# A change to a kernel

A Trainium2 kernel in raw Bass. Each change is traced through the code before it is run; then its result is given, and at the end why.

## The inputs

From the reference program:

~~~python
D_MODEL = 1024
BATCH = 1
SEQ = 512
DEPTH = 1
CHUNK = 64
Q_BLOCK = 128
CONV_DIM = D_MODEL // 2
CONV_WIDTH = 3
N_HEADS = 8
NOPE_DIM = 64
ROPE_DIM = 32
V_DIM = 64
Q_LORA = 384
KV_LORA = 256
ROPE_THETA = 10000.0
D_FF = 2816
PLE_DIM = 256
EPS = 1e-6
QK_DIM = NOPE_DIM + ROPE_DIM
SPLIT_SIZES = (CONV_DIM, CONV_DIM, CONV_DIM, Q_LORA, KV_LORA, ROPE_DIM, D_MODEL, D_MODEL)
N_IN = CONV_DIM * 3 + Q_LORA + KV_LORA + ROPE_DIM + 2 * D_MODEL
DEPTH_2 = 2
N_MIXERS = 3
EXPAND = 2
D_INNER = EXPAND * D_MODEL
GLA_HEADS = 4
GLA_DK = D_MODEL // GLA_HEADS
GLA_DV = D_INNER // GLA_HEADS
GLA_RANK = 16
GLA_GATE_NORM = 16.0
GLA_CHUNK = 64
DSA_HEADS = 16
DSA_HEAD_DIM = D_INNER // DSA_HEADS
IDX_HEADS = 8
IDX_DIM = 64
TOPK_MAX = 256
ATTN_SCALE = DSA_HEAD_DIM ** -0.5
INDEX_SCALE = (IDX_HEADS ** -0.5) * (IDX_DIM ** -0.5)
CONV_WIDTH_2 = 31
ROPE_THETA_2 = 500000.0
DSA_ROT_DIM = DSA_HEAD_DIM // 4
IDX_ROT_DIM = IDX_DIM // 4
ALPHA = (2 * DEPTH_2) ** 0.25
NORM_EPS = 1e-5
def setup_inputs(seed=0):
    out = dict(first_inputs(seed))
    for name, value in second_inputs(seed + 1).items():
        if name != "x":
            out[name + "_2"] = value
    return out
def setup_inputs(seed=0):
    import zlib
    import numpy as np
    out = dict(_drawn_inputs(seed))
    spreads = {}
    factors = {'g_q_lat': 8.0,
     'g_kv_lat': 7.359,
     'b_ffn_conv': 7.149,
     'gla_b_a_2': 7.194,
     'gla_gn_g_2': 8.0}
    for name, (base, spread) in spreads.items():
        noise = np.random.default_rng([zlib.crc32(name.encode()), seed]).standard_normal(out[name].shape)
        drawn = base * np.exp(spread * noise) if base else spread * noise
        out[name] = __import__('jax').numpy.asarray(drawn.astype(out[name].dtype))
    for name, factor in factors.items():
        out[name] = (out[name] * factor).astype(out[name].dtype)
    return out
~~~

## The kernel

This version passes the check below. Parts that the changes do not touch are left out, as marked.

~~~python
import numpy as np
from contextlib import ExitStack
import concourse.bass as bass
from concourse import mybir
F32 = mybir.dt.float32
F32R = mybir.dt.float32r
I32 = mybir.dt.int32
U32 = mybir.dt.uint32
ACT = mybir.ActivationFunctionType
ALU = mybir.AluOpType
P = 128
T = 512
QT = T // P
D = 1024
KD = D // P
# ... lines 16 to 20 left out
JF = DFF // P
# ... lines 22 to 27 left out
GH, GDK, GDV, GRANK = 4, 256, 512, 16
GATE_NORM = 16.0
CHUNK = 64
# ... lines 31 to 53 left out
SLOTS = 2
# ... lines 55 to 72 left out
GLA_BLOCKS = (GDV // P - 1,) + tuple(range(GDV // P - 1))
# ... lines 74 to 125 left out
class Steps:
    def __init__(self, sem, names, n=1):
        self.sem, self.names, self.n = sem, names, n
# ... lines 129 to 132 left out
    def at(self, name, i=0):
        return i * self.per + (self.credit + self.names.index(name) + 1)
    def done(self, ins, name):
# ... lines 136 to 147 stand in the diff
        def sb(name, shape, dt):
            return ctx.enter_context(nc.sbuf_tensor(name, shape, dt))
# ... lines 150 to 152 left out
        w_hi = sb("w_hi", [P, SLOTS, 8, P], F32R)
        w_lo = sb("w_lo", [P, SLOTS, 8, P], F32R)
# ... lines 155 to 159 left out
        ebuf = eb[:, 0:8, :]
        fbuf = eb[:, 8:16, :]
        r2 = sb("r2", [P, 32 * T], F32R)
        fx = sb("fx", [P, 12, T], F32)
# ... lines 164 to 167 left out
        st = sb("st", [P, 64], F32)
        ps = [ctx.enter_context(nc.psum_tensor(f"bank{b}", [P, T], F32)) for b in range(8)]
        def const(name):
            width = dict(CONST_COLS)[name]
            return cst[:, C0[name]:C0[name] + width]
        def gcol(name, i):
            return gain[:, bass.ds(G0[name] + i, 1)]
        ident, ones = const("ident"), const("ones")[:, 0:P]
        rs, acc, sq = fx[:, 0, :], fx[:, 1, :], fx[:, 2, :]
        def pair(at, n, x=r2):
# ... lines 178 to 199 left out
        at_hi, at_lo = pair(16, 3)
        ga_hi, ga_lo = pair(22, 5)
# ... lines 202 to 217 left out
        INDEX_BANKS = (0, 1, 3, 4, 5, 6)
# ... lines 219 to 232 left out
        krows = (slice(64, 128), slice(0, 64))
        rrows = (slice(0, 32), slice(64, 96))
        orows = (slice(0, 64), slice(64, 128))
        rs_square, conv_a, conv_c, conv_y, conv_b = fx[:, 2, :], fx[:, 1, :], fx[:, 9, :], fx[:, 10, :], fx[:, 11, :]
# ... lines 237 to 242 stand in the diff
            return fx[:, 3 if hh else 10, :]
        landed = [sem(f"landed{r}") for r in range(RAW)]
# ... lines 245 to 256 left out
        S = {}
# ... lines 258 to 260 left out
        M8 = range(KD)
# ... lines 262 to 299 left out
        def res_pairs(first, later):
            return [x for m in range(0, KD, 2) for x in [f"{a}{m + n}" for n in range(2) for a in first] + [f"{later}{m}", f"{later}{m + 1}"]]
        stage("res2", 1, ["e4", "sqrt", "e5", "hi0", "e6", "e7", "hi1", "k0", "k1"] + res_pairs(["hi"], "k")[4:],
              ["rs"] + res_pairs(["sc", "h"], "lo"), ["e4", "sum", "e5", "root", "e6"])
        stage("ple1", 1, ["g0", "g1", "sq0", "g2", "sq1", "g3", "sq2", "sq3"] + [f"{a}{m}" for m in range(4, KD) for a in ("g", "sq")],
              ["e0", "e1", "e2", "v1", "e3", "v2", "v3"] + [f"{a}{m}" for m in range(4, KD - 1) for a in "ev"] + [f"e{KD - 1}"], [])
        stage("res3", 1, ["sqrt"] + res_pairs(["hi"], "t"), ["rs"] + res_pairs(["sc", "h"], "lo"), ["sum", "root"])
        QK = ["q0", "q1", "k0", "k1"]
# ... lines 308 to 356 stand in the diff
            OUT, Y = [f"o{b}" for b in GLA_BLOCKS], [f"y{m}" for m in M8 if m % 2 == 0]
            gla_pe += gla_names(p, *OUT, "osum")
            if first:
                gla_pe += gla_names(n, "A0") + gla_names(p, *Y) + gla_names(n, "A1")
            elif inner:
                gla_pe += gla_names(n, "A0") + gla_names(p, *Y[:4 if n < GH - 1 else 2]) + gla_names(n, "A1")
# ... lines 363 to 390 left out
        for g, (n, first, end, tiles) in enumerate(index_groups()):
# ... lines 392 to 441 left out
        def _(sp):
# ... lines 443 to 468 left out
            def load_index_keys(r):
                keys, weights = U0["idx"] + 2, U0["idx"] + 5
                blocks = raw[:, r, :].rearrange("p (k n) -> p k n", n=P)
                sp.dma_start(blocks[:, :, ID:ID + IH], ins["weights"][weights].rearrange("p (k n) -> p k n", n=P)[:, :, 0:IH]).then_inc(wi_in, 16)
                sp.wait_ge(wi_in, 16)
                sp.dma_start(blocks[:, :, 0:ID], ins["weights"][keys].rearrange("p (k n) -> p k n", n=P)[:, :, 0:ID]).then_inc(landed[r], 16)
# ... lines 475 to 545 left out
        def _(pool):
# ... lines 547 to 551 left out
            def split_half(u, r):
# ... lines 553 to 556 left out
                pool.tensor_scalar(hi, raw[:, r, 0:4 * P], 1.0, 0.0, ALU.mult, ALU.add).then_inc(half_hi, 1)
                pool.wait_ge(half_hi, n)
                pool.tensor_tensor(lo, raw[:, r, 0:4 * P], hi.bitcast(F32), ALU.subtract).then_inc(half_ready, 1)
            def split(u, r, free, w=8 * P, at=0):
# ... lines 561 to 566 left out
                pool.tensor_scalar(hi, raw[:, r, at:w], 1.0, 0.0, ALU.mult, ALU.add).then_inc(hi_ready, 1)
                pool.wait_ge(hi_ready, u + 1)
                pool.tensor_tensor(lo, raw[:, r, at:w], hi.bitcast(F32), ALU.subtract).then_inc(split_ready, 1)
# ... lines 570 to 588 left out
        def _(pe):
            def split_mm(o, ah, al, bh, bl, start, stop, skip=False):
                pe.matmul(o, ah, bh, start=start, stop=False, skip_group_check=skip)
                pe.matmul(o, ah, bl, start=False, stop=False, skip_group_check=skip)
                return pe.matmul(o, al, bh, start=False, stop=stop, skip_group_check=skip)
            def blocks(o, s, kbs, xh, xl, stop=True, start=True):
# ... lines 595 to 598 left out
            def unit(u, parity, bank, xh=op_hi, xl=op_lo):
                pe.wait_ge(split_ready, u + 1)
                blocks(ps[bank][:, :], parity, [(k, k) for k in range(8)], xh, xl).then_inc(unit_done, 1)
# ... lines 602 to 641 left out
            blocks(ps[5][:, :], 0, [(k, k) for k in range(6, KD)], op_hi, op_lo, start=False).then_inc(unit_done, 1)
# ... lines 643 to 651 left out
            blocks(ps[6][:, :], 1, [(k, k) for k in range(6, KD)], op_hi, op_lo, start=False).then_inc(unit_done, 1)
# ... lines 653 to 692 left out
            def mla_key(n):
# ... lines 694 to 696 left out
                blocks(ps[0][:, :], attn_unit(f"h{n}") % 2, [(3 + k, k) for k in range(2)], kvn_hi, kvn_lo).then_inc(unit_done, 1)
# ... lines 698 to 783 left out
            def mix_out(u, s, m):
                pe.wait_ge(split_ready, u + 1)
                blocks(ps[4 * m + 2][:, :], s, [(k, k) for k in range(4)], ya_hi, ya_lo)
                blocks(ps[4 * m + 3][:, :], s, [(4 + k, k) for k in range(4)], ob_hi, ob_lo).then_inc(unit_done, 1)
# ... lines 788 to 816 left out
            blocks(ps[0][:, :], u % 2, late, mix_hi, mix_lo, start=False).then_inc(unit_done, 1)
            blocks(ps[1][:, :], (u + 1) % 2, early[4:] + late, mix_hi, mix_lo, start=False).then_inc(unit_done, 1)
# ... lines 819 to 879 left out
            blocks(ps[4][:, :], u % 2, [(k, k) for k in range(6, KD)], op_hi, op_lo, start=False).then_inc(unit_done, 1)
# ... lines 881 to 908 left out
                pe.wait_ge(up_d.sem, up_d.at("lo", HJ - 2))
# ... lines 910 to 925 left out
                                        pe.wait_ge(up_d.sem, up_d.at("lo", HJ - 1))
# ... lines 927 to 943 left out
                                    pe.wait_ge(up_d.sem, up_d.at("lo", HJ - 1))
# ... lines 945 to 1001 left out
            blocks(ps[4][:, :], (u + 3) % 2, [(k, k) for k in range(KD - 2, KD)], op_hi, op_lo, start=False).then_inc(unit_done, 1)
            res_blockwise(u + 1, res3_a, res3_d, False, range(3, 4))
            pe.wait_ge(d.sem, d.at("w_hi"))
            for m in range(KD):
                if m >= 4:
                    pe.wait_ge(d.sem, d.at(f"mn{m - 4}"))
                mm = pe.matmul(ps[4 + (m + 1) % 4][:, :], w_hi[0:rank_rows, (u + 5) % 2, m], ga_hi[0:rank_rows, 0], start=True, stop=True)
                if m < KD - 1:
# ... lines 1010 to 1019 stand in the diff
                if p == 0:
                    pe.wait_ge(gla_d.sem, gla_d.at(f"mn{4 + (3, 0, 1, 2).index(b)}"))
                    bank = 4 + (b + 2) % 4
                else:
                    bank = b
                    if p < GH - 1:
                        pe.wait_ge(a.sem, a.at(f"{('k0', 'q1', 'k1', 'q0')[b]}c_{p + 1}"))
# ... lines 1027 to 1032 left out
            def gla_values(c, p):
                u = gla_unit(f"v{c}_{p}")
                pe.wait_ge(split_ready, u + 1)
                for t in range(QT):
                    if c == 0:
                        if p:
                            pe.wait_ge(a.sem, a.at(f"{('k0', 'q1', 'k1', 'q0')[t]}c_{p}"))
                        else:
                            pe.wait_ge(gla_d.sem, gla_d.at(QK[t]))
# ... lines 1042 to 1052 left out
            def gla_query_key(x, p):
                b = ("k0", "q1", "k1", "q0").index(x)
                if p == 1 and x == "q0":
                    pe.wait_ge(a.sem, a.at("z1_0"))
                elif p == 1:
                    pe.wait_ge(d.sem, d.at(f"vl{b}_0"))
                elif b < 3:
                    pe.wait_ge(d.sem, d.at(f"y{5 + b}_{p - 2}"))
# ... lines 1061 to 1093 stand in the diff
                pe.wait_ge(d.sem, d.at(f"on3_{p}"))
                z.done(full_sum(7), f"osum_{p}")
            def gla_project(p, first=0, end=KD):
# ... lines 1097 to 1100 left out
                for m in range(first, end):
# ... lines 1102 to 1106 left out
                    bank = (7, 0, 1, 2)[m % 4]
# ... lines 1108 to 1111 left out
                    elif m < 4:
                        if p < GH - 1:
                            pe.wait_ge(d.sem, d.at(f"vl{bank}_{p + 1}"))
                        else:
                            pe.wait_ge(d.sem, d.at(f"y{m + 4}_{p - 1}"))
                    else:
                        pe.wait_ge(yd.sem, yd.at(f"y{m - 4}{name}"))
                        if p == GH - 2:
                            pe.wait_ge(a.sem, a.at(f"osqrt_{p + 1}" if bank == 7 else f"z{bank}_{p + 1}"))
# ... lines 1121 to 1260 left out
            blocks(ps[2][:, :], (u + 6) % 2, [(k, k) for k in range(KD)], x2_hi, x2_lo).then_inc(unit_done, 1)
# ... lines 1262 to 1339 left out
            def dsa_out(pair, c, first=0, end=8):
# ... lines 1341 to 1343 left out
                for b in range(first, end):
                    m, k = b // 4, 4 * c + b % 4
                    bank = (0, 3)[pair % 2] + m
# ... lines 1347 to 1414 left out
        def _(act):
            def hi(steps, name, o, i_):
                steps.done(act.activation(o, i_, ACT.Copy), name)
# ... lines 1418 to 1449 left out
            act.wait_ge(z.sem, z.at("sum"))
# ... lines 1451 to 1482 left out
            def mla_query_in(n):
                if n >= NH:
                    return
                act.wait_ge(z.sem, z.at(f"q_{n}"))
# ... lines 1487 to 1607 left out
            act.wait_ge(z.sem, z.at("sum"))
# ... lines 1609 to 1625 left out
            for half in (0, 1):
                name = f"up{half}"
                a, d, z = enter(act, "act", name)
                def ffn_block(i, banks):
                    for n, x in enumerate("gv"):
# ... lines 1631 to 1634 left out
                        a.done(act.activation(fx[:, 5 + n, :], ps[banks + n][:, :], ACT.Identity, bias=gcol("b_ffn_conv", blk),
                                              scale=gcol("conv_ffn_w", blk + 4 * JF)), f"{x}0")
# ... lines 1637 to 1676 left out
            def res_root(bank):
                act.wait_ge(z.sem, z.at("sum"))
# ... lines 1679 to 1736 left out
            for m in M8:
# ... lines 1738 to 1741 left out
                a.done(act.activation(ebuf[:, m], ps[4 + (m + 1) % 4][:, :], ACT.Abs, bias=gcol("gla_b_a_2", m)), f"ab{m}")
            for some in (range(2), range(2, KD)):
                for m in some:
                    act.wait_ge(a.sem, a.at(f"ab{m}"))
                    a.done(act.activation(ebuf[:, m], ebuf[:, m], ACT.Exp, scale=-1.0), f"ex{m}")
# ... lines 1747 to 1755 stand in the diff
            def gla_copy_out(n, p):
                if p >= GH:
# ... lines 1758 to 1764 stand in the diff
                if p == 0:
                    act.wait_ge(d.sem, d.at("g5_0"))
                else:
# ... lines 1768 to 1813 stand in the diff
                act.wait_ge(unit_done, gla_unit(f"v3_{p}") + 1)
                if p:
                    act.wait_ge(z.sem, z.at(f"o{GLA_BLOCKS[-1]}_{p - 1}"))
# ... lines 1817 to 1826 stand in the diff
                    if n >= 2:
                        act.wait_ge(d.sem, d.at(f"oacc{GLA_BLOCKS[n - 2]}_{p}"))
# ... lines 1829 to 1832 left out
            def gla_gated_high(b, p):
                act.wait_ge(d.sem, d.at(f"oz{b}_{p}"))
                if p == GH - 1:
                    act.wait_ge(z.sem, z.at(f"o{GLA_BLOCKS[-1]}_{p}"))
# ... lines 1837 to 1861 stand in the diff
                if first:
# ... lines 1863 to 1886 stand in the diff
                gla_gated_high(0, p)
# ... lines 1888 to 1891 left out
                gla_gated_high(1, p)
# ... lines 1893 to 1909 stand in the diff
                    if m % 4 < 3:
# ... lines 1911 to 1913 left out
                    hi(a, f"e{m}", ebuf[:, m, :], ps[m % 3][:, :])
# ... lines 1915 to 1975 left out
            for b in range(5):
# ... lines 1977 to 1980 left out
                bank = ps[INDEX_BANKS[b]]
# ... lines 1982 to 2075 left out
        def _(dve):
            def lo(steps, name, o, src, high):
                steps.done(dve.tensor_tensor(o, src, high.bitcast(F32), ALU.subtract), name)
            def mul(steps, name, o, x, y):
                steps.done(dve.tensor_tensor(o, x, y, ALU.mult), name)
            def add(steps, name, o, x, y):
# ... lines 2082 to 2084 left out
            def sync(steps, name, i=0):
                dve.wait_ge(steps.sem, steps.at(name, i))
            def at(tile, i):
                return tile[:, bass.ds(i, 1), :].rearrange("p a t -> p (a t)")
# ... lines 2089 to 2482 left out
            for m in range(0, KD, 2):
                res_sum(m, ebuf, "g_ple_post", ps[5][:, :], last_tile, "t")
                res_sum(m + 1, ebuf, "g_ple_post", ps[5][:, :], last_tile, "t")
                res_low(m, last_tile)
                res_low(m + 1, last_tile)
# ... lines 2488 to 2494 stand in the diff
            s = gla_up_unit % SLOTS
            d.done(dve.tensor_copy(w_hi[32:64, s], w_lo[0:32, s]), "w_lo")
            d.done(dve.tensor_copy(w_hi[64:96, s], w_hi[0:32, s]), "w_hi")
            for m in M8:
                sync(a, f"ab{m}")
                d.done(dve.tensor_scalar(gate_low(m), ps[4 + (m + 1) % 4][:, :], gcol("gla_b_a_2", m), 0.0, ALU.add, ALU.min), f"mn{m}")
# ... lines 2501 to 2509 stand in the diff
                sync(gate_a, f"ln{m}")
                sync(gate_d, f"mn{m}")
                d.done(dve.tensor_tensor(ebuf[:, m], gate_low(m), ebuf[:, m], ALU.subtract), f"g{m}_0")
# ... lines 2513 to 2563 stand in the diff
            def gla_weights(p):
# ... lines 2565 to 2585 stand in the diff
                    if n:
                        sync(d, f"oacc{GLA_BLOCKS[n - 1]}_{p}")
                    accumulate(d, f"oacc{b}_{p}", n == 0, gsq(n))
            def gla_gated(b, p):
                sync(a, f"z{b}_{p}")
                sync(a, f"osq{b}_{p}")
                stt(d, f"on{b}_{p}", gla_tile(b), h[:, 4 + b], gcol("gla_gn_g_2", p * 4 + b), ps[4 + b][:, :], ALU.mult, ALU.mult)
# ... lines 2593 to 2603 left out
            def gla_add(m, p):
# ... lines 2605 to 2607 left out
                    dve.wait_ge(unit_done, gla_unit(f"y{m // 2}_{p}") + 1)
                add(d, f"y{m}_{p}", fbuf[:, m], fbuf[:, m], ps[(7, 0, 1, 2)[m % 4]][:, :])
# ... lines 2610 to 2652 stand in the diff
                    gla_gated(1, p)
                    gla_gated(2, p)
# ... lines 2655 to 2662 left out
                if not first:
                    gla_gated(2, p)
                gla_normalised(2, p)
                gla_gated_low(1, p)
                gla_gated_low(2, p)
                if first:
# ... lines 2669 to 2702 stand in the diff
                    gla_scans(0, n + 1)
                    gla_add(3, p)
# ... lines 2705 to 2896 left out
            def dsa_mask(q, n):
                sync(z, f"s{q}_{n}")
                bias = fx[:, 3 + q, 0:P * (q + 1)] if q else const("causal")[:, T - P:T]
# ... lines 2900 to 2959 left out
def weight_units(a):
# ... lines 2961 to 2963 left out
        at = 0
# ... lines 2965 to 2973 left out
        for at, c, n in pieces:
# ... lines 2975 to 3014 left out
        first = half * HJ
# ... lines 3016 to 3028 left out
    qk = GH * GDK
# ... lines 3030 to 3073 left out
def constants():
# ... lines 3075 to 3080 left out
    mla, causal = np.zeros((P, T), np.float32), np.zeros((P, T), np.float32)
# ... lines 3082 to 3087 left out
    def frequencies(theta, rot, period):
        half = rot // 2
        inv = (np.float32(1.0) / np.float32(theta) ** (np.arange(half, dtype=np.float32) * np.float32(2.0 / rot))).astype(np.float32)
# ... lines 3091 to 3121 left out
~~~

## The check

Each version is built for the chip and then run in the instruction-level simulator with its race detector on. The run must end, and the outputs must be finite and agree with the reference within bounds. A version can fail by a data race, a semaphore race, a deadlock, NaN or inf, wrong values, a read of memory that it has not written, or a refusal by the build. The simulator fills memory that was never written with NaN and refuses most reads of bytes that still belong to an earlier tile.

## Change 1, to the kernel above

~~~diff
--- before.py
+++ after.py
@@ -136,12 +136,10 @@
         assert self.names[self.next] == name, (self.names[self.next], name)
         self.next = (self.next + 1) % self.per
         ins.then_inc(self.sem, 1)
-def q_span(j):
-    start = sum(T - (P * m + CHUNK) for m in range(j))
-    return start, T - (P * j + CHUNK)
-GLA_BANK = [(5, 0), (6, 0), (6, q_span(1)[1]), (5, q_span(0)[1])]
+GLA_BANK = [(4, 0), (5, 0), (6, 0), (5, T - P)]
 GLA_PACK = [sum(T - P * m for m in range(j)) for j in range(QT)]
 GLA_AT = sum(T - P * m for m in range(QT))
+GLA_SET = T + GLA_AT
 def build(nc, ins, out):
     ctx = ExitStack()
     with ctx:
@@ -237,6 +235,20 @@
         GLA_ORDER = (0, 3, 1, 2)
         def gla_gated_out(p):
             return (go_hi, go_lo) if p < GH - 1 else (gv_hi, gv_lo)
+        def gla_gates(b):
+            return fx[:, 3 + b, :]
+        ga_spread = fx[:, 5:12, :].rearrange("p k t -> p (k t)")
+        def gla_key(b):
+            return ga_spread[:, b * GLA_SET:b * GLA_SET + T]
+        def gla_query(b):
+            return ga_spread[:, b * GLA_SET + T:(b + 1) * GLA_SET]
+        key_hi, key_lo = ga_hi[:, 0:2], ga_lo[:, 0:2]
+        query_hi, query_lo = [x[:, 2:5].rearrange("p k t -> p (k t)")[:, 0:GLA_AT] for x in (ga_hi, ga_lo)]
+        weight_hi, weight_lo = [x.rearrange("p k t -> p (k t)")[:, 0:GLA_AT] for x in (at_hi, at_lo)]
+        later_keys = const("reset")[:, 0:P]
+        def gla_product(j):
+            bank, c = GLA_BANK[j]
+            return ps[bank][:, c:c + T - j * P]
         def gla_tile(b):
             return h[:, 4 + b] if b == 3 else ps[4 + b][:, :]
         def dsa_query_tile(hh):
@@ -308,49 +320,44 @@
         rank_rows = 96
         gla_low_unit, gla_up_unit = U0["gla_a"] + 3, U0["gla_a"] + 5
         stage("gla_a", 1, ["ah0", "ah1"] + [f"ab{m}" for m in M8] + ["ex0", "ex1", "ln0", "ln1"] + [f"{a}{m}" for a in ("ex", "ln") for m in range(2, KD)],
-              ["zero_at", "al", "w_lo", "w_hi"] + [f"mn{m}" for m in M8] + QK, [f"a{m}" for m in range(KD - 1)])
+              ["later", "al", "w_lo", "w_hi"] + [f"mn{m}" for m in M8] + QK, [f"a{m}" for m in range(KD - 1)])
         def gla_names(p, *names):
             return [f"{x}_{p}" for x in names if 0 <= p < GH]
-        def gla_keys_act(b, p):
-            return gla_names(p, f"x{b}kt", f"h{b}kt", *[f"x{b}s{j}" for j in range(QT)])
-        def gla_queries_act(b, p):
-            return gla_names(p, f"h{b}ks", *[f"x{b}j{j}" for j in range(QT)])
+        def gla_decays_act(b, p):
+            return gla_names(p, *[f"x{b}k{j}" for j in range(QT)], *[f"x{b}q{j}" for j in range(QT)])
         def gla_scan_dve(b, p):
-            return gla_names(p, f"s64{b}", f"sgl{b}", f"ne{b}", f"po{b}")
+            return gla_names(p, f"sgl{b}", f"ne{b}", f"po{b}")
         def gla_queries_dve(b, p):
-            return gla_names(p, *[f"m{b}j{j}" for j in range(QT)])
+            return gla_names(p, *[f"m{b}q{j}" for j in range(1, QT)], f"l{b}q")
         def gla_gated(p):
             return gla_names(p, *[f"z{b}" for b in GLA_BLOCKS])
         VH, VL = [f"vh{t}" for t in range(QT)], [f"vl{t}" for t in range(QT)]
-        gla_act = (gla_names(0, "x0qt", "h0qt") + gla_keys_act(0, 0) + gla_queries_act(0, 0) + gla_gated(0)
-                   + gla_names(0, "h0qj", "x1qt", "x1kt", *VH, "h1qt") + gla_keys_act(1, 0)[1:] + gla_names(1, "q0c")
-                   + gla_queries_act(1, 0) + gla_names(1, "k0c") + gla_names(0, "h1qj") + gla_names(1, "q1c", "x0qt"))
-        gla_dve = (gla_names(0, "g0", "g1") + gla_scan_dve(0, 0) + gla_names(0, *[f"g{m}" for m in range(2, KD)], "m0qt", "l0qt", "m0kt", "l0kt", "m0ks", "l0ks")
-                   + gla_queries_dve(0, 0) + gla_names(0, "l0qj") + gla_scan_dve(1, 0) + gla_names(0, "m1qt", *VL, "l1qt", "m1kt", "l1kt", "m1ks", "l1ks")
-                   + gla_queries_dve(1, 0) + gla_names(0, "l1qj") + gla_scan_dve(0, 1))
+        gla_act = (gla_decays_act(0, 0) + gla_names(0, "h0k") + gla_gated(0) + gla_names(0, "h0q") + gla_decays_act(1, 0)
+                   + gla_names(0, *VH, "h1k") + gla_names(1, "q0c", "k0c") + gla_names(0, "h1q") + gla_names(1, "q1c") + gla_decays_act(0, 1))
+        gla_dve = (gla_names(0, "g0", "g1") + gla_scan_dve(0, 0) + gla_scan_dve(1, 0) + gla_names(0, *[f"g{m}" for m in range(2, KD)], "m0k", "m0q0", "l0k")
+                   + gla_queries_dve(0, 0) + gla_names(0, "m1k", *VL, "m1q0", "l1k") + gla_queries_dve(1, 0) + gla_scan_dve(0, 1))
         gla_pe = gla_names(0, "A0", "A1")
         for p in range(GH):
             first, inner, last, n = p == 0, 0 < p < GH - 1, p == GH - 1, p + 1
-            gla_act += gla_names(p, "ath") + gla_names(n, *["k1c"] * first)
-            gla_act += gla_names(n, *["q0c"] * inner, "h0qt") + gla_names(n, "x0kt", *["k0c"] * inner) + gla_keys_act(0, n)[1:]
-            gla_act += gla_names(n, *["q1c"] * inner) + gla_queries_act(0, n) + gla_names(n, *["k1c"] * (not first), "h0qj")
+            gla_act += gla_names(p, *[f"ath{j}" for j in range(QT)]) + gla_names(n, *["k1c"] * first)
+            gla_act += gla_names(n, *["q0c", "k0c"] * inner, "h0k", *["q1c"] * inner, *["k1c"] * inner, "h0q")
             gla_act += gla_names(p, *["z3", "z0"] * last, *[f"osq{b}" for b in GLA_BLOCKS])
-            gla_act += gla_names(n, *["x1qt", "x1kt"] * inner) + gla_names(p, *["z3", "z0"] * inner, "osqrt", "oh0", "oh3")
+            gla_act += gla_decays_act(1, n) * inner + gla_names(p, *["z3", "z0"] * inner, "osqrt", "oh0", "oh3")
             gla_act += gla_names(p, *["z1", "z2"] * (not first), "oh1", "oh2")
-            gla_act += gla_names(n, *(VH + ["x1qt", "h1qt", "x1kt"]) * first, *["h1qt"] * (not first)) + gla_keys_act(1, n)[1:] + gla_queries_act(1, n)
-            gla_act += gla_names(n, *VH * (not first), "h1qj") + gla_names(n + 1, "x0qt")
-            gla_dve += gla_names(p, *[f"ad{j}" for j in range(QT)], *[f"{a}{j}" for j in range(QT) for a in ("ac", "ao")][:-1], "atl")
-            gla_dve += gla_names(n, "m0qt", "l0qt", "m0kt", "l0kt", "m0ks", "l0ks") + gla_queries_dve(0, n) + gla_names(n, "l0qj")
-            gla_dve += gla_names(p, *[f"oacc{b}" for b in GLA_BLOCKS]) + gla_scan_dve(1, n) * (not first) + gla_names(n, *["m1qt"] * (not first))
+            gla_act += (gla_names(n, *VH) + gla_decays_act(1, n)) * first + gla_names(n, "h1k")
+            gla_act += gla_names(n, *VH * (not first), "h1q") + gla_decays_act(0, n + 1)
+            gla_dve += gla_names(p, *[f"cp{j}" for j in range(QT)], *[f"atl{j}" for j in range(QT)])
+            gla_dve += gla_names(n, "m0k", "m0q0", "l0k") + gla_queries_dve(0, n)
+            gla_dve += gla_names(p, *[f"oacc{b}" for b in GLA_BLOCKS]) + gla_scan_dve(1, n) * (not first) + gla_names(n, *["m1k"] * (not first))
             gla_dve += gla_names(p, "on3", "on0", *["on1", "on2"] * first, "ors", "oz0", "oz3", "ol0", "ol3", *["on1"] * (not first), "oz1",
                                  *["on2"] * (not first), "oz2", "ol1", "ol2")
             if first:
-                gla_dve += gla_names(n, *VL) + gla_scan_dve(1, n) + gla_names(n, "m1qt", "l1qt", "m1kt") + gla_names(p, "y0")
-                gla_dve += gla_names(n, "l1kt", "m1ks") + gla_names(p, "y1") + gla_names(n, "l1ks") + gla_names(p, "y2") + gla_queries_dve(1, n)
-                gla_dve += gla_names(p, "y3") + gla_names(n, "l1qj") + gla_names(p, "y4", "y5") + gla_scan_dve(0, n + 1) + gla_names(p, "y6", "y7")
+                gla_dve += gla_names(n, *VL) + gla_scan_dve(1, n) + gla_names(n, "m1k", "m1q0", "l1k") + gla_names(p, "y0")
+                gla_dve += gla_names(n, "m1q1") + gla_names(p, "y1") + gla_names(n, "m1q2", "m1q3") + gla_names(p, "y2", "y3")
+                gla_dve += gla_names(n, "l1q") + gla_names(p, "y4", "y5") + gla_scan_dve(0, n + 1) + gla_names(p, "y6", "y7")
             elif inner:
-                gla_dve += gla_names(n, "l1qt", "m1kt", "l1kt", "m1ks", "l1ks") + gla_queries_dve(1, n) + gla_names(n, "vl0", "vl1", "vl2")
-                gla_dve += gla_names(p, "y0") + gla_names(n, "l1qj") + gla_names(p, "y1") + gla_names(n, "vl3") + gla_names(p, "y2")
+                gla_dve += gla_names(n, "m1q0", "l1k", "m1q1", "m1q2", "m1q3", "vl0", "vl1", "vl2")
+                gla_dve += gla_names(p, "y0") + gla_names(n, "l1q") + gla_names(p, "y1") + gla_names(n, "vl3") + gla_names(p, "y2")
                 gla_dve += gla_scan_dve(0, n + 1) + gla_names(p, "y3", *["y4", "y5", "y6", "y7"] * (n < GH - 1))
             else:
                 gla_dve += gla_names(p - 1, "y4", "y5", "y6", "y7")
@@ -1010,10 +1017,6 @@
                     z.done(mm, f"a{m}")
                 else:
                     mm.then_inc(unit_done, 1)
-            qt_h, kt_h, ks_h = ga_hi[:, 0], ga_hi[:, 1], ga_hi[:, 2]
-            qt_l, kt_l, ks_l = ga_lo[:, 0], ga_lo[:, 1], ga_lo[:, 2]
-            qj_h, qj_l = ga_hi[:, 3:5].rearrange("p k t -> p (k t)"), ga_lo[:, 3:5].rearrange("p k t -> p (k t)")
-            ath, atl = at_hi.rearrange("p k t -> p (k t)"), at_lo.rearrange("p k t -> p (k t)")
             gla_d = d
             a, d, z = enter(pe, "pe", "gla", ())
             def gla_gate(b, p):
@@ -1061,33 +1064,31 @@
                 u = gla_unit(f"{x}_{p}")
                 unit(u, u % 2, q0_bank(p) if x == "q0" else b)
             def gla_products(b, p):
-                pe.wait_ge(d.sem, d.at(f"l{b}qj_{p}"))
+                pe.wait_ge(d.sem, d.at(f"l{b}q_{p}"))
                 if b == 0:
                     if p == 0:
                         pe.wait_ge(a.sem, a.at("z2_0"))
                     else:
                         pe.wait_ge(d.sem, d.at(f"ol2_{p - 1}"))
                 for j in range(QT):
-                    t = slice(j * P, (j + 1) * P)
-                    split_mm(ps[4][:, t], kt_h[:, t], kt_l[:, t], qt_h[:, t], qt_l[:, t],
-                             b == 0 and j == 0, b == 1, skip=True)
-                    q0, n = q_span(j)
-                    bank, o = GLA_BANK[j]
-                    mm = split_mm(ps[bank][:, o:o + n], ks_h[:, t], ks_l[:, t], qj_h[:, q0:q0 + n], qj_l[:, q0:q0 + n],
-                                  b == 0 and o == 0, b == 1, skip=True)
+                    t, o = slice(j * P, (j + 1) * P), GLA_PACK[j]
+                    later = slice(o, o + T - j * P)
+                    mm = split_mm(gla_product(j), key_hi[:, b, t], key_lo[:, b, t], query_hi[:, later], query_lo[:, later],
+                                  b == 0 and GLA_BANK[j][1] == 0, b == 1, skip=True)
                 z.done(mm, f"A{b}_{p}")
             def gla_out(p):
                 pe.wait_ge(d.sem, d.at(f"vl3_{p}"))
-                pe.wait_ge(d.sem, d.at(f"atl_{p}"))
                 if p:
                     pe.wait_ge(d.sem, d.at(f"y{4 if p < GH - 1 else 0}_{p - 1}"))
                 for b in GLA_BLOCKS:
                     if p == 0 and 4 + b == q0_bank(1):
                         pe.wait_ge(a.sem, a.at("q0c_1"))
                     for j in range(QT):
-                        o = GLA_PACK[j]
+                        if b == GLA_BLOCKS[0]:
+                            pe.wait_ge(d.sem, d.at(f"atl{j}_{p}"))
+                        later = slice(GLA_PACK[j], GLA_PACK[j] + T - j * P)
                         mm = split_mm(ps[4 + b][:, j * P:T], gv_hi[:, j, b * P:(b + 1) * P], gv_lo[:, j, b * P:(b + 1) * P],
-                                      ath[:, o:o + T - j * P], atl[:, o:o + T - j * P], j == 0, j == QT - 1)
+                                      weight_hi[:, later], weight_lo[:, later], j == 0, j == QT - 1)
                     z.done(mm, f"o{b}_{p}")
             def gla_sum(p):
                 pe.wait_ge(d.sem, d.at(f"oacc2_{p}"))
@@ -1747,9 +1748,6 @@
                 for m in some:
                     act.wait_ge(a.sem, a.at(f"ex{m}"))
                     a.done(act.activation(ebuf[:, m], ebuf[:, m], ACT.Ln, bias=const("one")), f"ln{m}")
-            g64, gl = fx[:, 3, :], fx[:, 4, :]
-            ex, tm = fx[:, 5:7, :].rearrange("p k t -> p (k t)"), fx[:, 7:9, :].rearrange("p k t -> p (k t)")
-            atf = fx[:, 9:12, :].rearrange("p k t -> p (k t)")
             gsq = sweep((2, 0))
             inv = 1.0 / GATE_NORM
             a, d, z = enter(act, "act", "gla", ())
@@ -1758,7 +1756,7 @@
                     return
                 c = QK.index(n)
                 act.wait_ge(unit_done, gla_unit(f"{n}_{p}") + 1)
-                act.wait_ge(d.sem, d.at(f"m{n[1]}{'j3' if n[0] == 'q' else 'ks'}_{p - 1}"))
+                act.wait_ge(d.sem, d.at(f"m{n[1]}{'q3' if n[0] == 'q' else 'k'}_{p - 1}"))
                 a.done(act.activation(h[:, c], ps[(q0_bank(p), 1, 0, 2)[c]][:, :], ACT.Copy, scale=GDK ** -0.5 if c < 2 else 1.0), f"{n}c_{p}")
             def gla_gate(b, p):
                 act.wait_ge(unit_done, gla_unit(f"g{b}_{p}") + 1)
@@ -1768,46 +1766,34 @@
                     act.wait_ge(d.sem, d.at(f"{'ol' if b == 3 else 'on'}{b}_{p - 1}"))
                 bank = b if p else 4 + (b + 2) % 4
                 a.done(act.activation(h[:, 4 + b], ps[bank][:, :], ACT.Silu), f"z{b}_{p}")
-            def gla_query_decay(b, p):
+            def gla_decays(b, p):
                 if p >= GH:
                     return
                 act.wait_ge(d.sem, d.at(f"po{b}_{p}"))
-                a.done(act.activation(ex[:, 0:T], g64, ACT.Exp, scale=inv), f"x{b}qt_{p}")
+                gl, keys, queries = gla_gates(b), gla_key(b), gla_query(b)
+                for j in range(QT):
+                    t = slice(j * P, (j + 1) * P)
+                    a.done(act.activation(keys[:, t], gl[:, t], ACT.Exp, scale=-inv, bias=st[:, 8 * b + 4 + j:8 * b + 5 + j]), f"x{b}k{j}_{p}")
+                for j in range(QT):
+                    o = GLA_PACK[j]
+                    a.done(act.activation(queries[:, o:o + T - j * P], gl[:, j * P:T], ACT.Exp, scale=inv, bias=st[:, 8 * b + j:8 * b + j + 1]),
+                           f"x{b}q{j}_{p}")
+            def gla_key_high(b, p):
+                if p >= GH:
+                    return
+                act.wait_ge(d.sem, d.at(f"m{b}k_{p}"))
+                if p:
+                    act.wait_ge(z.sem, z.at(f"A{b}_{p - 1}"))
+                hi(a, f"h{b}k_{p}", key_hi[:, b], gla_key(b))
             def gla_query_high(b, p):
                 if p >= GH:
                     return
-                act.wait_ge(d.sem, d.at(f"m{b}qt_{p}"))
+                act.wait_ge(d.sem, d.at(f"m{b}q{QT - 1}_{p}"))
                 if b:
                     act.wait_ge(z.sem, z.at(f"A0_{p}"))
                 elif p:
                     act.wait_ge(z.sem, z.at(f"A1_{p - 1}"))
-                hi(a, f"h{b}qt_{p}", ga_hi[:, 0], tm[:, 0:T])
-            def gla_key_decay(b, p):
-                if p >= GH:
-                    return
-                act.wait_ge(d.sem, d.at(f"m{b}qt_{p}"))
-                a.done(act.activation(ex[:, 0:T], g64, ACT.Exp, scale=-inv), f"x{b}kt_{p}")
-            def gla_key_high(b, p):
-                if p >= GH:
-                    return
-                act.wait_ge(d.sem, d.at(f"m{b}kt_{p}"))
-                hi(a, f"h{b}kt_{p}", ga_hi[:, 1], tm[:, 0:T])
-                for j in range(QT):
-                    t = slice(j * P, (j + 1) * P)
-                    a.done(act.activation(ex[:, t], gl[:, t], ACT.Exp, scale=-inv, bias=st[:, 8 * b + 4 + j:8 * b + 5 + j]), f"x{b}s{j}_{p}")
-            def gla_state_high(b, p):
-                if p >= GH:
-                    return
-                act.wait_ge(d.sem, d.at(f"m{b}ks_{p}"))
-                hi(a, f"h{b}ks_{p}", ga_hi[:, 2], tm[:, 0:T])
-                for j in range(QT):
-                    q0, n = q_span(j)
-                    a.done(act.activation(ex[:, q0:q0 + n], gl[:, T - n:T], ACT.Exp, scale=inv, bias=st[:, 8 * b + j:8 * b + j + 1]), f"x{b}j{j}_{p}")
-            def gla_across_high(b, p):
-                if p >= GH:
-                    return
-                act.wait_ge(d.sem, d.at(f"m{b}j{QT - 1}_{p}"))
-                hi(a, f"h{b}qj_{p}", ga_hi[:, 3:5].rearrange("p k t -> p (k t)"), tm)
+                hi(a, f"h{b}q_{p}", query_hi, gla_query(b))
             def gla_values_high(p):
                 if p >= GH:
                     return
@@ -1817,10 +1803,11 @@
                 for t in range(QT):
                     hi(a, f"vh{t}_{p}", gv_hi[:, t], ps[t][:, :])
             def gla_weights_high(p):
-                act.wait_ge(d.sem, d.at(f"ac{QT - 1}_{p}"))
                 if p:
                     act.wait_ge(z.sem, z.at(f"o{GLA_BLOCKS[-1]}_{p - 1}"))
-                hi(a, f"ath_{p}", at_hi.rearrange("p k t -> p (k t)")[:, 0:GLA_AT], atf[:, 0:GLA_AT])
+                for j in range(QT):
+                    act.wait_ge(d.sem, d.at(f"cp{j}_{p}"))
+                    hi(a, f"ath{j}_{p}", weight_hi[:, GLA_PACK[j]:GLA_PACK[j] + T - j * P], gla_product(j))
             def gla_squares(p):
                 for n, b in enumerate(GLA_BLOCKS):
                     act.wait_ge(z.sem, z.at(f"o{b}_{p}"))
@@ -1837,25 +1824,19 @@
                 elif p:
                     act.wait_ge(unit_done, gla_unit(f"y3_{p - 1}") + 1)
                 hi(a, f"oh{b}_{p}", gla_gated_out(p)[0][:, b], gla_tile(b))
-            gla_query_decay(0, 0)
-            gla_query_high(0, 0)
-            gla_key_decay(0, 0)
+            gla_decays(0, 0)
             gla_key_high(0, 0)
-            gla_state_high(0, 0)
             for b in GLA_BLOCKS:
                 gla_gate(b, 0)
-            gla_across_high(0, 0)
-            gla_query_decay(1, 0)
-            gla_key_decay(1, 0)
+            gla_query_high(0, 0)
+            gla_decays(1, 0)
             gla_values_high(0)
-            gla_query_high(1, 0)
             gla_key_high(1, 0)
             gla_copy_out("q0", 1)
-            gla_state_high(1, 0)
             gla_copy_out("k0", 1)
-            gla_across_high(1, 0)
+            gla_query_high(1, 0)
             gla_copy_out("q1", 1)
-            gla_query_decay(0, 1)
+            gla_decays(0, 1)
             for p in range(GH):
                 first, inner, last = p == 0, 0 < p < GH - 1, p == GH - 1
                 gla_weights_high(p)
@@ -1863,24 +1844,18 @@
                     gla_copy_out("k1", p + 1)
                 if inner:
                     gla_copy_out("q0", p + 1)
-                gla_query_high(0, p + 1)
-                gla_key_decay(0, p + 1)
-                if inner:
                     gla_copy_out("k0", p + 1)
                 gla_key_high(0, p + 1)
                 if inner:
                     gla_copy_out("q1", p + 1)
-                gla_state_high(0, p + 1)
-                if inner:
                     gla_copy_out("k1", p + 1)
-                gla_across_high(0, p + 1)
+                gla_query_high(0, p + 1)
                 if last:
                     gla_gate(3, p)
                     gla_gate(0, p)
                 gla_squares(p)
                 if inner:
-                    gla_query_decay(1, p + 1)
-                    gla_key_decay(1, p + 1)
+                    gla_decays(1, p + 1)
                     gla_gate(3, p)
                     gla_gate(0, p)
                 gla_root(p)
@@ -1893,17 +1868,12 @@
                 gla_gated_high(2, p)
                 if first:
                     gla_values_high(p + 1)
-                    gla_query_decay(1, p + 1)
-                    gla_query_high(1, p + 1)
-                    gla_key_decay(1, p + 1)
-                else:
-                    gla_query_high(1, p + 1)
+                    gla_decays(1, p + 1)
                 gla_key_high(1, p + 1)
-                gla_state_high(1, p + 1)
                 if not first:
                     gla_values_high(p + 1)
-                gla_across_high(1, p + 1)
-                gla_query_decay(0, p + 2)
+                gla_query_high(1, p + 1)
+                gla_decays(0, p + 2)
             def layer_norm(name, k, n):
                 a, d, z = enter(act, "act", name, ())
                 def project_out(m):
@@ -2488,7 +2458,7 @@
             a, d, z = enter(dve, "dve", "gla_a")
             def gate_low(m):
                 return h[:, 2 + m] if 2 <= m < 6 else fx[:, 5 + m if m < 2 else m - 6, :]
-            d.done(dve.memset(fx[:, 9:12, :], 0.0), "zero_at")
+            d.done(dve.tensor_tensor_scan(later_keys, ones, ident, 1.0, ALU.mult, ALU.subtract), "later")
             sync(a, "ah1")
             lo(d, "al", ga_hi[64:96, 0], ps[4][0:32, :], ga_hi[0:32, 0])
             dve.wait_ge(split_ready, gla_up_unit + 1)
@@ -2501,9 +2471,6 @@
             for c, n in enumerate(QK):
                 d.done(dve.tensor_scalar(h[:, c], ps[c][:, :], GDK ** -0.5 if c < 2 else 1.0, None, ALU.mult), n)
             gate_a, gate_d = a, d
-            g64, gl = fx[:, 3, :], fx[:, 4, :]
-            ex, tm = fx[:, 5:7, :].rearrange("p k t -> p (k t)"), fx[:, 7:9, :].rearrange("p k t -> p (k t)")
-            atf = fx[:, 9:12, :].rearrange("p k t -> p (k t)")
             gsq = sweep((2, 0))
             a, d, z = enter(dve, "dve", "gla", ())
             def gla_log_gate(m):
@@ -2513,51 +2480,41 @@
             def gla_scans(b, p):
                 if p >= GH:
                     return
-                g = ebuf[:, 2 * p + b]
+                g, gl = ebuf[:, 2 * p + b], gla_gates(b)
                 sync(d, f"g{2 * p + b}_0")
-                if b:
-                    sync(a, f"x0j{QT - 1}_{p}")
-                elif p:
-                    sync(a, f"x1j{QT - 1}_{p - 1}")
-                d.done(dve.tensor_tensor_scan(g64, const("reset"), g, 0.0, ALU.mult, ALU.add), f"s64{b}_{p}")
+                if p:
+                    sync(a, f"x{b}q{QT - 1}_{p - 1}")
                 d.done(dve.tensor_tensor_scan(gl, const("ones"), g, 0.0, ALU.mult, ALU.add), f"sgl{b}_{p}")
                 sync(d, f"sgl{b}_{p}")
-                ends = gl.rearrange("p (j t) -> p j t", t=P)[:, :, P - 1]
-                d.done(dve.tensor_scalar(st[:, 8 * b:8 * b + 4], ends, -1.0 / GATE_NORM, None, ALU.mult), f"ne{b}_{p}")
-                d.done(dve.tensor_scalar(st[:, 8 * b + 4:8 * b + 8], ends, 1.0 / GATE_NORM, None, ALU.mult), f"po{b}_{p}")
-            def gla_decayed(b, n, p):
+                middles = gl.rearrange("p (j t) -> p j t", t=P)[:, :, CHUNK - 1]
+                d.done(dve.tensor_scalar(st[:, 8 * b:8 * b + 4], middles, -1.0 / GATE_NORM, None, ALU.mult), f"ne{b}_{p}")
+                d.done(dve.tensor_scalar(st[:, 8 * b + 4:8 * b + 8], middles, 1.0 / GATE_NORM, None, ALU.mult), f"po{b}_{p}")
+            def gla_keys(b, p):
                 if p >= GH:
                     return
-                name = ("qt", "kt", "ks")[n]
-                if n < 2 and p:
-                    sync(a, f"{'qk'[n]}{b}c_{p}")
-                sync(a, f"x{b}{name}_{p}" if n < 2 else f"x{b}s{QT - 1}_{p}")
-                if n:
-                    sync(d, f"l{b}{('qt', 'kt')[n - 1]}_{p}")
-                elif b:
-                    sync(d, f"l0qj_{p}")
-                elif p:
-                    sync(d, f"l1qj_{p - 1}")
-                mul(d, f"m{b}{name}_{p}", tm[:, 0:T], h[:, b if n == 0 else 2 + b], ex[:, 0:T])
-            def gla_decayed_low(b, n, p):
+                if p:
+                    sync(a, f"k{b}c_{p}")
+                sync(a, f"x{b}k{QT - 1}_{p}")
+                mul(d, f"m{b}k_{p}", gla_key(b), h[:, 2 + b], gla_key(b))
+            def gla_keys_low(b, p):
                 if p >= GH:
                     return
-                name = ("qt", "kt", "ks")[n]
-                sync(a, f"h{b}{name}_{p}")
-                lo(d, f"l{b}{name}_{p}", ga_lo[:, n], tm[:, 0:T], ga_hi[:, n])
-            def gla_across(b, p):
+                sync(a, f"h{b}k_{p}")
+                lo(d, f"l{b}k_{p}", key_lo[:, b], gla_key(b), key_hi[:, b])
+            def gla_queries(b, p, blocks):
                 if p >= GH:
                     return
-                sync(d, f"l{b}ks_{p}")
-                for j in range(QT):
-                    q0, n = q_span(j)
-                    sync(a, f"x{b}j{j}_{p}")
-                    mul(d, f"m{b}j{j}_{p}", tm[:, q0:q0 + n], h[:, b, T - n:T], ex[:, q0:q0 + n])
-            def gla_across_low(b, p):
+                if p:
+                    sync(a, f"q{b}c_{p}")
+                for j in blocks:
+                    later = gla_query(b)[:, GLA_PACK[j]:GLA_PACK[j] + T - j * P]
+                    sync(a, f"x{b}q{j}_{p}")
+                    mul(d, f"m{b}q{j}_{p}", later, h[:, b, j * P:T], later)
+            def gla_queries_low(b, p):
                 if p >= GH:
                     return
-                sync(a, f"h{b}qj_{p}")
-                lo(d, f"l{b}qj_{p}", ga_lo[:, 3:5].rearrange("p k t -> p (k t)"), tm, ga_hi[:, 3:5].rearrange("p k t -> p (k t)"))
+                sync(a, f"h{b}q_{p}")
+                lo(d, f"l{b}q_{p}", query_lo, gla_query(b), query_hi)
             def gla_value_low(t, p):
                 sync(a, f"vh{t}_{p}")
                 lo(d, f"vl{t}_{p}", gv_lo[:, t], ps[t][:, :], gv_hi[:, t])
@@ -2565,21 +2522,11 @@
                 sync(z, f"A1_{p}")
                 dve.sem_inc(dve_held, 1)
                 for j in range(QT):
-                    o = GLA_PACK[j]
-                    if j == 0 and p:
-                        sync(d, f"atl_{p - 1}")
-                    d.done(dve.copy_predicated(atf[:, o:o + P], const("tri").bitcast(U32), ps[4][:, j * P:(j + 1) * P]), f"ad{j}_{p}")
+                    d.done(dve.copy_predicated(gla_product(j)[:, 0:P], later_keys.bitcast(U32), const("causal")[:, 0:P]), f"cp{j}_{p}")
                 for j in range(QT):
-                    o = GLA_PACK[j]
-                    q0, n = q_span(j)
-                    bank, c = GLA_BANK[j]
-                    sync(d, f"ad{j}_{p}")
-                    d.done(dve.tensor_copy(atf[0:CHUNK, o + CHUNK:o + P], ps[bank][0:CHUNK, c:c + CHUNK]), f"ac{j}_{p}")
-                    if j < QT - 1:
-                        d.done(dve.tensor_copy(atf[:, o + P:o + T - j * P], ps[bank][:, c + CHUNK:c + n]), f"ao{j}_{p}")
-                sync(a, f"ath_{p}")
-                lo(d, f"atl_{p}", at_lo.rearrange("p k t -> p (k t)")[:, 0:GLA_AT], atf[:, 0:GLA_AT],
-                   at_hi.rearrange("p k t -> p (k t)")[:, 0:GLA_AT])
+                    later = slice(GLA_PACK[j], GLA_PACK[j] + T - j * P)
+                    sync(a, f"ath{j}_{p}")
+                    lo(d, f"atl{j}_{p}", weight_lo[:, later], gla_product(j), weight_hi[:, later])
             def gla_square_sums(p):
                 for n, b in enumerate(GLA_BLOCKS):
                     sync(a, f"osq{b}_{p}")
@@ -2610,43 +2557,34 @@
             gla_log_gate(0)
             gla_log_gate(1)
             gla_scans(0, 0)
+            gla_scans(1, 0)
             for m in range(2, KD):
                 gla_log_gate(m)
-            gla_decayed(0, 0, 0)
-            gla_decayed_low(0, 0, 0)
-            gla_decayed(0, 1, 0)
-            gla_decayed_low(0, 1, 0)
-            gla_decayed(0, 2, 0)
-            gla_decayed_low(0, 2, 0)
-            gla_across(0, 0)
-            gla_across_low(0, 0)
-            gla_scans(1, 0)
-            gla_decayed(1, 0, 0)
+            gla_keys(0, 0)
+            gla_queries(0, 0, (0,))
+            gla_keys_low(0, 0)
+            gla_queries(0, 0, (1, 2, 3))
+            gla_queries_low(0, 0)
+            gla_keys(1, 0)
             for t in range(QT):
                 gla_value_low(t, 0)
-            gla_decayed_low(1, 0, 0)
-            gla_decayed(1, 1, 0)
-            gla_decayed_low(1, 1, 0)
-            gla_decayed(1, 2, 0)
-            gla_decayed_low(1, 2, 0)
-            gla_across(1, 0)
-            gla_across_low(1, 0)
+            gla_queries(1, 0, (0,))
+            gla_keys_low(1, 0)
+            gla_queries(1, 0, (1, 2, 3))
+            gla_queries_low(1, 0)
             gla_scans(0, 1)
             for p in range(GH):
                 first, inner, n = p == 0, 0 < p < GH - 1, p + 1
                 gla_weights(p)
-                gla_decayed(0, 0, n)
-                gla_decayed_low(0, 0, n)
-                gla_decayed(0, 1, n)
-                gla_decayed_low(0, 1, n)
-                gla_decayed(0, 2, n)
-                gla_decayed_low(0, 2, n)
-                gla_across(0, n)
-                gla_across_low(0, n)
+                gla_keys(0, n)
+                gla_queries(0, n, (0,))
+                gla_keys_low(0, n)
+                gla_queries(0, n, (1, 2, 3))
+                gla_queries_low(0, n)
                 gla_square_sums(p)
                 if not first:
                     gla_scans(1, n)
-                    gla_decayed(1, 0, n)
+                    gla_keys(1, n)
                 gla_gated(3, p)
                 gla_gated(0, p)
                 if first:
@@ -2669,34 +2607,29 @@
                     for t in range(QT):
                         gla_value_low(t, n)
                     gla_scans(1, n)
-                    gla_decayed(1, 0, n)
-                    gla_decayed_low(1, 0, n)
-                    gla_decayed(1, 1, n)
+                    gla_keys(1, n)
+                    gla_queries(1, n, (0,))
+                    gla_keys_low(1, n)
                     gla_add(0, p)
-                    gla_decayed_low(1, 1, n)
-                    gla_decayed(1, 2, n)
+                    gla_queries(1, n, (1,))
                     gla_add(1, p)
-                    gla_decayed_low(1, 2, n)
+                    gla_queries(1, n, (2, 3))
                     gla_add(2, p)
-                    gla_across(1, n)
                     gla_add(3, p)
-                    gla_across_low(1, n)
+                    gla_queries_low(1, n)
                     gla_add(4, p)
                     gla_add(5, p)
                     gla_scans(0, n + 1)
                     gla_add(6, p)
                     gla_add(7, p)
                 elif inner:
-                    gla_decayed_low(1, 0, n)
-                    gla_decayed(1, 1, n)
-                    gla_decayed_low(1, 1, n)
-                    gla_decayed(1, 2, n)
-                    gla_decayed_low(1, 2, n)
-                    gla_across(1, n)
+                    gla_queries(1, n, (0,))
+                    gla_keys_low(1, n)
+                    gla_queries(1, n, (1, 2, 3))
                     for t in range(3):
                         gla_value_low(t, n)
                     gla_add(0, p)
-                    gla_across_low(1, n)
+                    gla_queries_low(1, n)
                     gla_add(1, p)
                     gla_value_low(3, n)
                     gla_add(2, p)
~~~

### Trace

1. The hunks, in order:
   - Constants: `GLA_BANK` becomes `[(4, 0), (5, 0), (6, 0), (5, T - P)]`. `GLA_SET` is new and `q_span` goes.
   - Views: gates in fx[3], fx[4]; key and query spreads in fx[5:12]; key, query and weight operands; `later_keys` over the `reset` constant; `gla_product(j)` in PSUM.
   - Step name lists for ACT, DVE and PE.
   - PE: products, and per-j waits in `gla_out`.
   - ACT: `gla_decays`, key and query highs, and weight highs read straight from PSUM.
   - DVE: a scan builds the mask, scans per b, in-place multiplies, and `gla_weights` masks PSUM in place.

2. Do the spreads fit? GLA_AT = 512+384+256+128 = 1280 and GLA_SET = 1792. Two sets make 3584 = 7·512, exactly fx[5:12]. `query_hi` takes 1280 of the 1536 columns in `[:, 2:5]`. They fit.

3. Is the arithmetic the same? `gl` is a running sum of log gates. Keys are exp(-(gl-mid)/16) and queries exp((gl-mid)/16), with mid at column 63 of each 128-block. The product is exp((gl_s-gl_t)/16), as required. Each factor spans at most 64 steps, the span that the old reset scan allowed. Masked entries can span 127 steps, but they are replaced before any read. Closed.

4. Mask: the scan computes state·1 − ident from 1.0. Row p is 1 for t<p and 0 from t=p on. Rows are keys and columns are queries, so ones mark keys later than the query. `copy_predicated` puts `const("causal")[:, 0:P]` there. Its constant lines are left out; it starts as `np.zeros((P, T))`, and the printed use of its last P columns as a bias fits a zero front. The old `reset` reader is removed; other readers are not printed.

5. Can set 0 overwrite gate data? `gate_low(0)`, `gate_low(1)` sit in fx[5], fx[6]. ACT waits `po0_0`, which follows g0 and g1 on DVE. `gate_low(6)`, `gate_low(7)` are fx[0], fx[1], outside. Set 1 waits `po1_0`. Clean.

6. Reuse across heads: `gla_scans(b, p)` waits `x{b}q3_{p-1}`, so gates and st biases have been read. `gla_decays(b, p)` waits `po{b}_p`, later on DVE than `l{b}q_{p-1}` and `l{b}k_{p-1}`. `key_hi[:, b]` waits `A{b}_{p-1}`. `query_hi` for b=1 waits `A0_p`, and for b=0 `A1_{p-1}`. The lows follow the highs. Closed.

7. Name order. Trip p=0 on ACT: ath0..3, k1c_1, h0k_1, h0q_1, osq, root and oh, vh, decays(1,1), h1k, h1q, decays(0,2), which matches the list. Inner trip p=1: q0c, k0c, h0k, q1c, k1c, h0q, which matches. Last trip: n=4 gives empty names and returning helpers. DVE at p=0 interleaves m1k, m1q0, l1k, y0, m1q1, y1, m1q2, m1q3, y2, y3, l1q, matching the calls.

8. Deadlock? h1q_0 needs A0_0; A0_0 needs l0q_0 and z2_0, both earlier in their queues. h0k_2 needs m0k_2, which needs k0c_2, issued just before; k0c_2 needs m0k_1, from the previous trip. `gla_out` waits `atl{j}`, which needs `ath{j}`, which needs `cp{j}`. No cycle.

9. Accumulation: bank 5 holds j=1 in columns 0–383 and j=3 in 384–511. For b=0 only `GLA_BANK[j][1] == 0` starts, so j=1 clears the bank and j=3, later in PE order, finds clear bits and overwrites. b=1 adds. Values are right, and PE is finished by `A1_p` before the mask.

10. Engines on these banks after `A1_p`. DVE runs `cp0` (bank 4), `cp1` (bank 5), `cp2` (bank 6), `cp3` (bank 5), with no wait between them. ACT runs `act.wait_ge(d.sem, d.at(f"cp{j}_{p}"))` and then `hi(...)` on `gla_product(j)`. Is anything between ath1 and cp3? ath1 reads bank 5 once cp1 is done. cp3 writes bank 5 columns 384–511 and waits for nothing on ACT. So ACT may read the bank while DVE writes it, on all 128 partitions, hence in every quadrant. The columns are disjoint, so the bytes do not race.

11. Disjoint columns do not save it: the Trainium skill's PSUM page says that two engines on one bank and quadrant at once collide even at different addresses, and that a colliding read mostly returns wrong data. Do durations keep them apart? With the skill's VectorE cost table, a 128-column PSUM operation takes about 250 ns, and a 512-column ScalarE read about 570 ns. Counting from the end of cp0, cp3 runs at about 520–780 and ath1 starts at about 570. They overlap on these estimates.

12. The second pair: `atl1` reads bank 5 on DVE after ath1, and `ath3` reads bank 5 on ACT after cp3. atl1 never waits for ath3. By the same estimates ath3 runs at about 1390–1640 and atl1 begins at about 1430. Reads against reads collide as well under that page.

13. Other j: bank 4 goes cp0, ath0, atl0 and bank 6 goes cp2, ath2, atl2, each chained by waits. The old code had DVE alone copy these banks out, then ACT read SBUF, so this sharing is new. `gla_out` writes bank 7 first and reaches bank 4 only after all four atl. Only bank 5 is exposed.

14. Operands: `copy_predicated` has a float PSUM output, an SBUF mask bitcast to U32 and SBUF data, all starting at partition 0. ACT and VectorE may both read and write PSUM in 4-byte types. No refusal is seen.

15. Forecast: layout, arithmetic, step order and slot reuse hold. The one fault is bank 5, where `ath1`/`cp3` and `ath3`/`atl1` are unordered accesses by two engines in each of the four heads. A bank conflict is the expected first failure. The remaining doubt is whether same-bank, disjoint-column accesses are reported.

Verdict before the run: it fails with a data race (chance of passing: 36 in 100).

### Result

The version failed with a data race.

~~~text
PsumBankConflict: PSUM bank conflict (core 0): Activation READ(bank5) and the earlier DVE WRITE(bank5) both use PSUM bank 5, partitions 0-31, and nothing orders them: the earlier instruction is DVE instruction #684 and engine Activation is only synchronized with DVE instructions through #682.
Prior Instruction I-12949 : DVE CopyPredicated out=[dt.float32@bank5_set+384:[[512, 128], [1, 128]]] in=[dt.uint32@cst_set+1792:[[2313, 128], [1, 128]], dt.float32@cst_set+1152:[[2313, 128], [1, 128]]]  update:S[dve_gla]++1
Current Instruction I-10299 : ACT Activation wait:S[dve_gla]>=265 out=[dt.float32r@r2_set+8704:[[16384, 128], [1, 384]]] in=[dt.float32@bank5_set:[[512, 128], [1, 384]], 0, 1, 0] func=ActivationFunctionType.Copy  update:S[act_gla]++1
~~~

## Trying a fix

Steps 10 and 12 found it: DVE #684, writing bank5+384, is `cp3`; the 384-column Activation read is `ath1`, synchronized only through #682, `cp1`. `ath1` needs `cp3` first, and `atl1` needs `ath3` first.

~~~diff
--- before.py
+++ after.py
@@ -1807,5 +1807,5 @@
                     act.wait_ge(z.sem, z.at(f"o{GLA_BLOCKS[-1]}_{p - 1}"))
                 for j in range(QT):
-                    act.wait_ge(d.sem, d.at(f"cp{j}_{p}"))
+                    act.wait_ge(d.sem, d.at(f"cp{QT - 1 if j else 0}_{p}"))
                     hi(a, f"ath{j}_{p}", weight_hi[:, GLA_PACK[j]:GLA_PACK[j] + T - j * P], gla_product(j))
             def gla_squares(p):
@@ -2526,5 +2526,5 @@
                 for j in range(QT):
                     later = slice(GLA_PACK[j], GLA_PACK[j] + T - j * P)
-                    sync(a, f"ath{j}_{p}")
+                    sync(a, f"ath{QT - 1 if j else 0}_{p}")
                     lo(d, f"atl{j}_{p}", weight_lo[:, later], gla_product(j), weight_hi[:, later])
             def gla_square_sums(p):
~~~

`ath1` to `ath3` now follow `cp3`, and `atl1` to `atl3` follow `ath3`, so ACT and DVE take turns on bank 5 in all four heads. No ACT step waits for an `atl`, so no cycle appears; step counts and space stay unchanged. The remaining risk is a fault hidden behind the first: another reader of the overwritten `reset` columns, or values, since `causal` is only likely zero in front. Chance of passing: 82 in 100.

The patched version passed the check.

The pass confirms that order on bank 5 was what the change lacked; the patched version was not run on a chip. It cures the fault. Only the j = 1 waits take effect: later steps already queue behind them. `ath1` gives up overlapping `cp2` and `cp3`, and `atl1` overlapping `ath2` and `ath3`. The words "needs `cp3` first" and "needs `ath3` first" are too strict: each pair needs an order, and the other order would also keep the two engines apart. "No ACT step waits for an `atl`" holds for direct waits only: `gla_squares` waits through `o{b}`. The remarks on `reset` and `causal` rested on left-out lines.

## Why change 1 failed

The deciding rule stands in the message and on the Trainium skill's PSUM page: two engines on one bank and 32-partition quadrant need an order, whatever the address. Before the change DVE alone copied these products out, and ACT read them from SBUF. A chip would be harmed whenever the accesses overlap: colliding reads mostly return wrong data, although a write that meets only a read landed intact.

The trace in hindsight. Step 10 decided it, before the run. Step 1 is false where it counts PE among the changed name lists: the diff leaves `gla_pe` as it was. Step 3 is false where it says "Each factor spans at most 64 steps". Keys do, but block 0 queries cover columns 0 to 511 around a middle at 63, so they span up to 448 steps. Beyond the middle they only decay, so the conclusion stands. The times in steps 11 and 12 recount correctly from the cost table; they remain estimates. Step 4 rested on left-out constant lines. The result settles step 15's doubt: disjoint columns of one bank are reported. Step 12's pair was not reached by the message; the patched version orders it.

To carry over. When a change lets two engines access PSUM products packed into one bank, check that every access by one engine is ordered against every access by the other, per bank and quadrant, not per column range.
